# A change to a kernel

A Trainium2 kernel in raw Bass. Each change is traced through the code before it is run; then its result is given, and at the end why.

## The inputs

From the reference program:

~~~python
D_MODEL = 1024
BATCH = 1
SEQ = 256
DEPTH = 2
MIX_WIDTH = D_MODEL
RWKV_WIDTH = MIX_WIDTH // 2
HEAD_SIZE = 64
RWKV_HEADS = RWKV_WIDTH // HEAD_SIZE
DECAY_LORA = 64
AAA_LORA = 64
MV_LORA = 32
GATE_LORA = 128
RWKV_COLS = 3 * RWKV_WIDTH + DECAY_LORA + AAA_LORA + GATE_LORA
POOL_WIDTH = MIX_WIDTH - RWKV_WIDTH
POOL_WINDOWS = (2, 4, 8, 16)
POOL_GROUP = POOL_WIDTH // len(POOL_WINDOWS)
IN_COLS = RWKV_COLS + POOL_WIDTH
GN_EPS = 64e-5
NORM_EPS = 1e-6
N_KEYS = 128
N_EXPERTS = N_KEYS * N_KEYS
PEER_HEADS = 8
PEER_QDIM = 256
PEER_HALF = PEER_QDIM // 2
PEER_TOPK = 16
TOK_BLOCK = 128
N_A_LAYERS = DEPTH // 2
N_B_LAYERS = DEPTH - N_A_LAYERS
D_RNN = D_MODEL
LRU_HEADS = 4
LRU_BLOCK = D_RNN // LRU_HEADS
CONV_WIDTH = 4
LRU_C = 8.0
MLA_HEADS = 16
QK_NOPE = 64
QK_ROPE = 32
V_HEAD = 64
Q_LORA = 384
KV_LORA = 256
ROPE_THETA = 10000.0
Q_BLOCK = 128
ATTN_SCALE = 1.0 / math.sqrt(QK_NOPE + QK_ROPE)
N_EXPERTS_2 = N_KEYS * N_KEYS
PEER_HALF_2 = PEER_QDIM // 2
def setup_inputs(seed=0):
    out = dict(first_inputs(seed))
    for name, value in second_inputs(seed + 1).items():
        if name != "x":
            out[name + "_2"] = value
    return out
def setup_inputs(seed=0):
    import zlib
    import numpy as np
    out = dict(_drawn_inputs(seed))
    spreads = {}
    factors = {'ln1_g': 4.77,
     'w_up': 5.05,
     'a0': 3.014,
     'a_up': 3.254,
     'vres_down': 5.455,
     'vres_mu': 6.845,
     'vres_v0': 5.183,
     'vres_up': 5.301,
     'k_k': 43.416,
     'k_a': 4.692,
     'r_k': 3.383,
     'lnx_g': 23.485,
     'lnx_b': 21.514,
     'pool_scale': 5.471,
     'ln2_g': 3.833,
     'lnf_g': 3.636,
     'norm_mix_g_2': 2.712,
     'norm_ffn_g_2': 3.09,
     'lru_ba_2': 8.0,
     'lru_bx_2': 5.598,
     'kv_ada_b_2': 5.929,
     'kv_norm_g_2': 8.0,
     'mla_kv_latent_g_2': 7.328,
     'mla_q_latent_g_2': 8.0,
     'final_g_2': 7.761}
    for name, (base, spread) in spreads.items():
        noise = np.random.default_rng([zlib.crc32(name.encode()), seed]).standard_normal(out[name].shape)
        drawn = base * np.exp(spread * noise) if base else spread * noise
        out[name] = __import__('jax').numpy.asarray(drawn.astype(out[name].dtype))
    for name, factor in factors.items():
        out[name] = (out[name] * factor).astype(out[name].dtype)
    return out
~~~

## The kernel

This version passes the check below. Parts that the changes do not touch are left out, as marked.

~~~python
from contextlib import ExitStack, contextmanager
import numpy as np
import concourse.bass as bass
from concourse import mybir
F32 = mybir.dt.float32
F32R = mybir.dt.float32r
U32 = mybir.dt.uint32
I32 = mybir.dt.int32
ALU = mybir.AluOpType
ACT = mybir.ActivationFunctionType
AX = mybir.AxisListType
P = 128
T = 256
D = 1024
DC = D // P
TT = T // P
RW = 512
G4 = RW // P
CH = 64
NCH = T // CH
HEADS = 8
TOPK = 16
KEYS = 128
EXPERTS = KEYS * KEYS
GN_EPS = 64e-5
EPS = 1e-6
DECAY = float(np.exp(-0.5))
WINDOWS = (2, 4, 8, 16)
# ... lines 29 to 58 left out
SEGS = {}
# ... lines 60 to 63 left out
def _plan():
    n = w = 0
    for l in range(4):
        mix = [[("in0", 18), ("out0", 8)], [("in1", 19), ("out1", 8)],
# ... lines 68 to 84 left out
TAKEN = {}
_e = 0
for _name in SEGS:
    TAKEN[_name] = _e
# ... lines 89 to 98 left out
AT_TAIL, IN_NORM = 2, [0, 2, 2, 4]
FOLDS_BEFORE = [0, 0, 48, 96, 160]
# ... lines 101 to 103 left out
SMALL = {"mix0": 64, "mix1": 128, "mix2": 144, "mix3": 176}
NORMS_BEFORE = {"out0": 1, "out1": 3, "lout": 6, "wo": 8}
HSPLIT = {"ffn0": 3, "ffn1": 6, "ffn2": 9, "ffn3": 13, "wo": 11}
EB = 4
POOL_FROM, POOL_TO = 2, 4
# ... lines 109 to 115 stand in the diff
              "Z0", "X1", "XT1", "Z1", "X2", "XT2", "Gm", "Z2", "X3", "XT3", "Z3", "X4", "XT4", "Z4", "XT5",
              "XA", "U0", "RpT", "Q", "W", "Y"):
    PRODUCTS += [(_name, 0), (_name, 1)]
BY_ACT = ("At", "Bt", "Kt", "Vt", "Gm", "XA", "U0")
NTH = {p: n for n, p in enumerate(PRODUCTS)}
# ... lines 121 to 141 left out
class Seen:
    def __init__(self, eng, chain):
        self.eng, self.chain_sem, self.base, self.here = eng, chain, {}, None
    def __call__(self, sem, k=1):
# ... lines 146 to 148 left out
        else:
# ... lines 150 to 152 left out
            self.eng.wait_ge(sem, at if i is None else i * per[sem.name] + at)
# ... lines 154 to 158 left out
    def link(self, ins, sem=None):
        sem = sem or self.chain_sem
        ins.then_inc(sem, 1)
        self(sem)
# ... lines 163 to 173 left out
def build(nc, x_in_dram, w_tiles, u_tiles, v_tiles, params, consts, lora, lru_w, mla_w, mla_uv, keys_t, pool_inv,
          positions, out):
    with ExitStack() as ctx:
        def sb(name, shape, dt=F32):
            return ctx.enter_context(nc.sbuf_tensor(name, shape, dt))
        def sem(name):
            return ctx.enter_context(nc.semaphore(name))
# ... lines 181 to 185 left out
        h_hi = sb("h_hi", [P, DC, T], F32R)
        h_lo = sb("h_lo", [P, DC, T], F32R)
        par = sb("par", [P, NPAR])
        cst = sb("cst", [P, 4, P])
# ... lines 190 to 197 left out
        ps = ctx.enter_context(nc.psum_tensor("ps", [P, 8, 512], F32))
        row_sums = lambda bank: ps[:, bank:bank + 3:2, 0:1].rearrange("p t one -> p (t one)")
        rinv_all = ps[:, 2, 0:T]
        ident, ones, head_ones, iota = (cst[:, k, :] for k in range(4))
        def pcol(name):
            a, n = PCOLS[name]
            return par[:, a:a + n]
# ... lines 205 to 228 left out
        rk = carve([("A", quad), ("B", quad), ("zp", (4, T + 16)), ("rw", (15, T)), ("late", (3, D)), ("dec", quad),
                    ("d1", quad), ("Pinv", quad), ("Pprev", quad), ("kk", quad), ("kp", quad), ("tmp", quad),
                    ("Pc", quad), ("a", quad), ("gate", quad), ("K", quad), ("R", quad), ("bonus", quad), ("y", quad),
                    ("lora", (20, P)), ("masks", (NCONST, CH)), ("pa", (4, T + 16)), ("pb", (4, T + 16)),
                    ("inv", quad), ("omu", (16,)), ("hn", (3, 2 * HEADS))])
        wide = carve([("w", (DC, T))])["w"]
# ... lines 235 to 259 left out
        choice = [("s2", (P,)), ("cand", (HEADS, 256)), ("c2", (256,)), ("eq", (HEADS // 2, TOPK, TOPK)),
                  ("val", (16, TOPK)), ("idx", (16, TOPK)), ("idf", (16, TOPK)), ("cs", (HEADS, TOPK)),
                  ("ci", (HEADS, TOPK)), ("hat", (2, HEADS, TOPK)), ("hatu", (2, HEADS, TOPK)),
                  ("e", (3, HEADS, TOPK)), ("den", (2, HEADS))]
        TK_SLOT = (KEYS - -(-sum(int(np.prod(shape)) for _, shape in choice) // T)) // EB * EB
        SC_SLOT = TK_SLOT - TT * 16 * P // T
        assert SC_SLOT > STEPS + PAIRS + 2 and TK_SLOT > LATE > SC_SLOT + 2 and (LATE + 1) % EB == 0 and KEYS - LATE == GROUPS + 1
        tk = carve([("w", (DC, T)), ("keys", (16, P)), ("q", (16, T)), ("gap", (SC_SLOT * T - 8192,)),
                    ("sc", (TT, 16, P)), *choice])
# ... lines 269 to 275 stand in the diff
        quad_buf = lambda n: rk[n].rearrange("p g t -> p (g t)")
        flat_of = lambda a: arena[:, a:a + D]
        dve_bufs = [rk["late"][:, 1, :], rk["late"][:, 2, :], flat_of(at_pa), flat_of(at_pa + 4 * (T + 16))]
        first_accs = [quad_buf("a"), quad_buf("gate"), fold_bufs[1], fold_bufs[0], acc[:, :],
# ... lines 280 to 292 left out
        def chunks_of(src, k):
            return src[:, :, k * 2 * CH:(k + 1) * 2 * CH].rearrange("p g (j t) -> p j g t", j=2)
        for k, c in enumerate(pair_at):
            c.update(A=chunks_of(rk["A"], k), B=chunks_of(rk["B"], k), K=chunks_of(rk["K"], k),
                     R=chunks_of(rk["R"], k), V=chunks_of(rk["rw"][:, 8:12, :], k))
        wa_hi, wa_lo = h_hi, h_lo
# ... lines 299 to 304 stand in the diff
        hi_done = sem("hi_done")
        lo_done = sem("lo_done")
        tile_used = sem("tile_used")
        taken = sem("taken")
        par_in = sem("par_in")
        x_in = sem("x_in")
        small_in = sem("small_in")
# ... lines 312 to 316 left out
        late_folded = sem("late_folded")
        late0_folded = sem("late0_folded")
        row_turned = sem("row_turned")
# ... lines 320 to 325 left out
        eps_in = sem("eps_in")
# ... lines 327 to 334 left out
        h_up = sem("h_up")
        h_split = sem("h_split")
# ... lines 337 to 355 left out
        bonus_mm = sem("bonus_mm")
        bonus_out = sem("bonus_out")
        bonus_v = sem("bonus_v")
        bonus_b = sem("bonus_b")
        y_in = sem("y_in")
# ... lines 361 to 370 stand in the diff
        blk_copied = sem("blk_copied")
        state_out = sem("state_out")
        pool_ready = sem("pool_ready")
        pool_mm = sem("pool_mm")
        mix_ready = sem("mix_ready")
# ... lines 376 to 429 left out
        def _(sp):
            sp.dma_start(par[:, :], params).then_inc(par_in, 16)
            sp.dma_start(cst[:, :, :], consts[:, 0:4, :]).then_inc(par_in, 16)
# ... lines 433 to 437 left out
            for name, (first, count, source, s0) in SEGS.items():
                def load(n, j, k, i, name=name, source=source, s0=s0):
                    if i is None and n < RAW:
                        sp.wait_ge(folded, FIRST - RAW + n + 1)
                    elif i is None and name == "out0" and n - RAW < SEGS[name][0]:
                        sp.wait_ge(late0_folded, n - SEGS[name][0] + 16 - RAW + 1)
# ... lines 444 to 446 left out
                    if source == "w":
                        src = w_tiles[bass.ds(s0 + k, 1)].rearrange("a p n -> p (a n)")
                    elif source == "u":
                        src = u_tiles[bass.ds(s0 * KEYS + k, 1)].rearrange("a p n -> p (a n)")
                    else:
                        src = v_tiles[s0, :, bass.ds(k, 1), :].rearrange("p a n -> p (a n)")
                    sp.dma_start(raw[:, slot, :], src).then_inc(loaded[slot], 16)
# ... lines 454 to 480 left out
            for c in range(DC):
                sp.wait_ge(fin, c + 1)
                sp.dma_start(out[:, c, :], wide[:, c, :]).then_inc(out_done, 16)
            sp.wait_ge(out_done, 16 * DC)
        @block.gpsimd
        def _(pool):
            seen = Seen(pool, chains["pool"])
            def fetch_late(l):
                first, count = ADA[l]
                pool.wait_ge(gated, T // 8 * l)
                for t in range(count):
                    if t >= 2:
                        pool.wait_ge(late_folded, FOLDS_BEFORE[l] + t - 1)
                    tile = 8 * FOLD_ORDER[l][t // 8] + t % 8
                    pool.dma_start(fold_bufs[t % 2], w_tiles[first + tile]).then_inc(ada_in[t % 2], 16)
            def middle_hots(l):
# ... lines 497 to 500 left out
                for m in range(n):
                    if m >= 2:
                        pool.wait_ge(gates_t, n * l + m - 1)
                    for q in range(POOL_FROM, POOL_TO):
                        t = 8 * m + q
# ... lines 506 to 511 stand in the diff
                        pool.wait_ge(arena_free, DC)
                    else:
                        pool.wait_ge(x_new, DC * l)
                    pool.wait_ge(row_turned, TURNED[l - 1] + IN_NORM[l])
                else:
                    pool.wait_ge(folded, FIRST - 2)
                if l < 2:
                    pool.dma_start(rk["lora"], lora[l]).then_inc(small_in, 16)
                    for h in (0, CH):
# ... lines 521 to 526 stand in the diff
                    pool.dma_start(ml["posi"].bitcast(I32), positions[0:1, :].broadcast_to([P, T])).then_inc(pos_in, 16)
                    for tt in range(TT):
# ... lines 529 to 531 left out
                    pool.dma_start(arena[:, a:a + 64 * P].rearrange("p (m k) -> p m k", k=P), mla_w).then_inc(small_in, 16)
                    pool.dma_start(ml["uv"], mla_uv).then_inc(small_in, 16)
                pool.wait_ge(h_split, DC * HSPLIT[f"ffn{l}"])
# ... lines 535 to 539 left out
        def _(act):
# ... lines 541 to 548 left out
            def ahead(name):
                first = SEGS[name][0]
                upper(first, first, None, name)
                upper(first + 1, first + 1, None, name)
            def uppers_and_squares(name, then):
                first, count = SEGS[name][:2]
                for k in range(2, count):
                    upper(first + k, first + k, None, name)
                    if k >= 3:
                        act.wait_ge(taken, TAKEN[name] + k - 2)
                        square_of(k - 3)
                upper(first + count, first + count, None, then)
                for c in range(count - 3, count):
                    act.wait_ge(taken, TAKEN[name] + c + 1)
                    square_of(c)
            def project(name, take_out, then=None):
                first, count = SEGS[name][:2]
                def step(n, j, k, i):
                    upper(n, j, i, name)
                    take_out(k, j % 2).then_inc(taken, 1)
                tiles_in_loops(act, first + 2, count - 2, step)
                for k in (count - 2, count - 1):
                    act.wait_ge(tile_used, first + k + 1)
                    take_out(k, (first + k) % 2).then_inc(taken, 1)
# ... lines 573 to 576 left out
            def square_of(c):
                act.activation(wide[:, c, :], x[:, c, :], ACT.Square).then_inc(squares, 1)
            def squares_from(ready, base):
                for c in range(DC):
                    act.wait_ge(ready, base + c + 1)
                    square_of(c)
            def norm(bank=2):
                seen(sumsq)
                act.activation(root_of_row, row_sums(bank), ACT.Sqrt, scale=1.0 / D, bias=eps[:, 0:1]).then_inc(root, 1)
            def modulate(shift):
                for c in range(DC):
                    seen(normed)
                    act.activation(h_hi[:, c, :], wide[:, c, :], ACT.Identity, bias=shift[:, c:c + 1]).then_inc(h_up, 1)
# ... lines 590 to 593 left out
            def rwkv(l):
# ... lines 595 to 599 left out
                def beside(p):
# ... lines 601 to 603 left out
                    if p + s == 2:
                        act.wait_ge(taken, got + 2)
                        act.activation(rw[:, 13, :], rw[:, 13, :], ACT.Sigmoid).then_inc(lora_in, 1)
                    if 1 <= p <= 4:
                        g = p - 1
                        act.wait_ge(taken, got + s + p)
# ... lines 610 to 612 left out
                    if p == 3:
                        seen(lora_mm)
                        for g in range(G4):
                            ins = act.activation(rk["dec"][:, g, :], quarter(2, g), ACT.Sigmoid,
                                                 bias=pcol(f"w0{l}")[:, g:g + 1])
                        ins.then_inc(dec_out, 1)
                    elif p == 4:
                        for g in range(G4):
                            ins = act.activation(rk["a"][:, g, :], quarter(4, g), ACT.Sigmoid,
                                                 bias=pcol(f"a0{l}")[:, g:g + 1])
                        seen.link(ins, a_out)
                    elif p == 5:
                        for g in range(G4):
                            ins = act.activation(rk["kp"][:, g, :], rk["a"][:, g, :], ACT.Identity, bias=gain[:, g:g + 1],
                                                 scale=k_a[:, g:g + 1])
                        ins.then_inc(kp_in, 1)
                    elif p == 6:
                        if l:
                            seen(vres_mm)
                            for g in range(G4):
                                ins = act.activation(rk["R"][:, g, :], quarter(2, g), ACT.Sigmoid,
                                                     bias=pcol("vres_v0")[:, g:g + 1])
                            ins.then_inc(vres_out, 1)
                    elif p == 7:
                        seen(kk_mm)
                        act.activation(rk["hn"][:, 0, :], ps[:, 4, 0:2 * HEADS], ACT.Sqrt).then_inc(kk_root, 1)
                    elif p == 8:
                        seen(cum_ready)
                        act.activation(rk["Pc"], rk["A"], ACT.Exp, scale=-DECAY).then_inc(decays, 1)
# ... lines 642 to 644 left out
                    elif p == 10:
                        of = lambda b: b.rearrange("p g (c t) -> p (g c) t", t=CH)
                        act.wait_ge(decays, 3 * l + 2)
                        act.copy(of(rk["Pprev"])[:, :, 1:], of(rk["Pc"])[:, :, 0:CH - 1]).then_inc(decays, 1)
# ... lines 649 to 654 left out
                for k in range(count):
# ... lines 656 to 659 left out
                    if 14 <= m < 18:
                        act.wait_ge(taken, got + k)
                        act.copy(rk["zp"][:, m - 14, 16:], ps[:, n % 2, 0:T]).then_inc(taken, 1)
                    else:
                        m = min(m, 14)
                        act.activation(rw[:, m, :], ps[:, n % 2, 0:T], ACT.Identity, scale=rk["omu"][:, m:m + 1])\
# ... lines 666 to 672 stand in the diff
                chunks(l)
                seen(bonus_v)
                for g in range(G4):
# ... lines 676 to 691 stand in the diff
                    act.copy(pair_at[k][name], pair_bank(NTH[name, k] % 8)).then_inc(blk_copied, 1)
                for name in ("At", "Bt", "Kt", "Vt", "Gm", "XA", "U0"):
                    out_of(name, 0)
                    out_of(name, 1)
            def lru():
# ... lines 697 to 720 left out
                def roots_of(half):
                    seen(beta_in)
                    for c in range(4 * half, 4 * half + 4):
                        act.activation(tau[:, c, :], tau[:, c, :], ACT.Sqrt).then_inc(beta, 1)
                seen(sp_a)
                seen.link(act.activation(sp[:, 1, :], sp[:, 0, :], ACT.Exp, scale=-1.0))
                act.activation(sp[:, 1, :], sp[:, 1, :], ACT.Ln, bias=ones[:, 0:1]).then_inc(sp_b, 1)
                for k in range(count):
# ... lines 729 to 733 left out
                    act.copy(to, ps[:, n % 2, 0:T]).then_inc(taken, 1)
# ... lines 735 to 765 left out
            def attention():
                pairs = lambda v, j: v[:, 2 * j:2 * j + 2, :].rearrange("p a t -> p (a t)")
# ... lines 768 to 860 left out
            def weights(l, m):
                act.wait_ge(away_done, GROUPS * l + m + 1)
                for q in range(4):
                    t = 8 * m + 4 + q
                    ins = act.activation(hot_cols[m % 2][:, 4 + q, :], hot_cols[m % 2][:, 4 + q, :], ACT.Relu,
                                         bias=sel[:, 2, t:t + 1], scale=minus_w[:, 4 * m + q:4 * m + q + 1])
# ... lines 867 to 946 left out
        def _(dve):
            seen = Seen(dve, chains["dve"])
            link = seen.link
            tts, ts, stt, cp = dve.tensor_tensor, dve.tensor_scalar, dve.scalar_tensor_tensor, dve.tensor_copy
# ... lines 951 to 954 left out
            def ahead(name):
                first = SEGS[name][0]
                lower(first, first, name)
                lower(first + 1, first + 1, name)
# ... lines 959 to 983 left out
            def add_bias(l, groups, bank):
                bias = pcol(f"ada_b{l}")
                a, b = 8 * groups[0], 8 * groups[-1] + 8
                if a >= 48:
                    return tts(mod_kv[:, a - 48:b - 48], ps[:, bank, a:b], pcol("kv_ada_b")[:, a - 48:b - 48], ALU.add)
                return tts(mods[:, a:b], ps[:, bank, a:b], bias[:, a:b], ALU.add)
            def modulation(l, groups, bank, turned):
                dve.wait_ge(row_turned, TURNED[l - 1] + turned)
                link(add_bias(l, groups, bank), mod_ready)
# ... lines 993 to 1013 left out
            def fold_late0(count):
                for _ in range(count):
                    t = len(late0)
                    late0.append(t)
                    g, kc = divmod(t, 8)
                    place = FIRST + SEGS["in0"][1] + t
                    dve.wait_ge(loaded[place % RAW], 16 * (place // RAW + 1))
                    into, c = first_accs[4 + g], c_act[:, 0, kc:kc + 1]
                    if kc == 0:
                        link(ts(into, raw[:, place % RAW, :], c, None, ALU.mult), late0_folded)
                    else:
                        link(stt(into, raw[:, place % RAW, :], c, into, ALU.mult, ALU.add), late0_folded)
# ... lines 1026 to 1034 left out
            def fold_late(l, g, kc, i):
# ... lines 1036 to 1044 left out
                done = g * 8 + kc + 1 if i is None else i * 8 + (g * 8 + kc + 1)
# ... lines 1046 to 1080 left out
            def rwkv(l):
                rw, kk, kp, a, v = rk["rw"], rk["kk"], rk["kp"], rk["a"], rk["rw"][:, 8:12, :]
                r, k_in, tmp, d1, hn = rw[:, 0:4, :], rw[:, 4:8, :], rk["tmp"], rk["d1"], rk["hn"]
# ... lines 1084 to 1089 left out
                halves = lambda b: b.rearrange("p (b g) t -> p b (g t)", b=2)
                spread = lambda b: b.rearrange("p g t -> p (g t)").rearrange("p (a h) -> p a h", h=CH)
# ... lines 1092 to 1145 left out
                for k in range(count):
# ... lines 1147 to 1151 left out
                    if not 14 <= m < 18:
                        m = min(m, 14)
                        seen(zm_done)
                        stt(rw[:, m, 1:], ps[:, n % 2, 0:T - 1], mu[:, m:m + 1], rw[:, m, 1:], ALU.mult, ALU.add)\
                            .then_inc(taken, 1)
# ... lines 1157 to 1159 left out
                dve.wait_ge(taken, TAKEN[name] + count)
                if l == 0:
                    dve.wait_ge(row_turned, 4)
# ... lines 1163 to 1189 left out
                tts(rk["bonus"], rk["bonus"], v, ALU.mult).then_inc(bonus_v, 1)
# ... lines 1191 to 1212 left out
                def new_state(c):
                    end = rk["Pc"][:, :, c * CH + CH - 1].unsqueeze(2).broadcast_to([P, G4, CH])
                    tts(states[:, c % 2], pair_bank(NTH["W", c // 2] % 8)[:, c % 2], end, ALU.mult)\
# ... lines 1216 to 1281 stand in the diff
                got = TAKEN["lin"]
                w = lambda k, c: pcol("conv_w")[:, 8 * k + c:8 * k + c + 1]
                def conv(c):
                    dve.wait_ge(taken, got + c + 1)
                    link(ts(xc[:, c, :], rp[:, c, 0:T], w(0, c), pcol("conv_b")[:, c:c + 1], ALU.mult, ALU.add))
# ... lines 1287 to 1291 left out
                def one_less(half):
# ... lines 1293 to 1295 left out
                    stt(tau[:, some, :], lr["sq"][:, some, :], 1.0, tau[:, some, :], ALU.add, ALU.mult).then_inc(beta_in, 1)
# ... lines 1297 to 1307 left out
                tts(sp[:, 0, :], sp[:, 0, :], pcol("lam"), ALU.max).then_inc(sp_a, 1)
# ... lines 1309 to 1312 left out
                ts(sp[:, 4, :], sp[:, 2, :], 8.0, None, ALU.mult).then_inc(sp_c, 1)
# ... lines 1314 to 1332 left out
                for c in range(DC):
                    seen(gelu_out)
                    tts(wide[:, c, :], lr["gate"][:, c, :], lr["hs"][:, c, :], ALU.mult).then_inc(mix_ready, 1)
                modulation(2, [2, 3, 4, 5], 4, 6)
                split_lower()
            def attention():
                posf, ang, cos, sin, tmp = ml["posf"], ml["ang"], ml["cos"], ml["sin"], ml["tmp"]
# ... lines 1340 to 1458 left out
            def choose(l):
# ... lines 1460 to 1467 left out
                for tt in range(TT):
                    for k in range(STEPS):
                        lower(first + STEPS * tt + k, first + STEPS * tt + k, name)
                        if k < PAIRS:
                            if k % 4 == 0:
                                seen(score_out)
                            src = tk["sc"][:, tt, k, :]
# ... lines 1475 to 1513 left out
            def gates(l):
# ... lines 1515 to 1531 left out
                def gate(m):
# ... lines 1533 to 1560 left out
            def experts_out(l):
# ... lines 1562 to 1564 left out
                def lower_gated(k, s, i, j):
                    dve.wait_ge(wah, k + (1 + KEYS * l))
                    tts(by_quads(wa_lo[:, j % 4, :]), act_slot(s, i), by_quads(wa_hi[:, j % 4, :].bitcast(F32)),
                        ALU.subtract).then_inc(wal, 1)
# ... lines 1569 to 1576 left out
                else:
# ... lines 1578 to 1590 left out
                    if groups == 6:
# ... lines 1592 to 1595 left out
                        dve.wait_ge(row_turned, TURNED[l] + 1)
# ... lines 1597 to 1608 left out
                if l < 3:
                    modulation(l + 1, FOLD_ORDER[l + 1][:AT_TAIL], 1, AT_TAIL)
                for m in range(4):
                    seen(moe_t)
# ... lines 1613 to 1619 stand in the diff
                    norm(pcol("kv_g"), mod_kv[:, 8:16], mod_kv[:, 0:8], "dkv")
                    attention()
# ... lines 1622 to 1644 left out
                elif l == 3:
                    inverse_root()
                    seen(rinv_wide)
                    for c in range(DC):
                        scaled_by(wide, pcol("final_g"), c, fin)
        @block.tensor
# ... lines 1651 to 1657 stand in the diff
                    if not (TAKEN[name] == 0 and i is None and k < 2):
                        pe.wait_ge(taken, k + (TAKEN[name] - 1))
# ... lines 1660 to 1672 stand in the diff
                            ins = mm(o, lo[:, c, :], h_hi[:, c, :], start=False, stop=(c == DC - 1))
                    ins.then_inc(tile_used, 1)
                if fresh and TAKEN[name] == 0:
                    step(first, first, 0, None, True)
                    step(first + 1, first + 1, 1, None)
                    a = 2
                elif fresh:
                    step(first, first, 0, None, True)
                    a = 1
                in_loops(pe, name, a, b or count, step)
            def column_sums(src, bank, g):
                for m in range(8):
                    ins = mm(ps[:, bank, 8 * g + m:8 * g + m + 1], src[:, m * P:(m + 1) * P], ones[:, 0:1],
                             start=True, stop=True)
                ins.then_inc(row_turned, 1)
            def late_sums(l, a, b, bank):
                for turn in range(a, b):
                    column_sums(late_acc(l, turn), bank, FOLD_ORDER[l][turn])
            def row_squares(c, bank=2):
                seen(squares)
                for tt in range(TT):
                    ins = mm(ps[:, bank + 2 * tt, 0:1], wide[:, c, tt * P:(tt + 1) * P], ones[:, 0:1], start=(c == 0),
                             stop=(c == DC - 1))
                if c == DC - 1:
                    ins.then_inc(sumsq, 1)
# ... lines 1698 to 1706 stand in the diff
                    if c:
                        pe.wait_ge(squares, DC * NORMS_BEFORE[name] + c + 1)
                    for tt in range(TT):
                        ins = mm(ps[:, 2 + 2 * tt, 0:1], wide[:, c, tt * P:(tt + 1) * P], ones[:, 0:1], start=(c == 0),
# ... lines 1711 to 1713 left out
            def latent_squares(n):
                seen(lat_squares)
# ... lines 1716 to 1726 stand in the diff
                        at = tt * HEADS + 2 * g
                        ins = mm(ps[:, bank, at:at + 2], src[:, g, tt * P:(tt + 1) * P], head_ones[:, 0:P:CH],
                                 start=True, stop=True)
                return ins
            def by_head(src, bank):
# ... lines 1732 to 1739 stand in the diff
                products(name, 0, s + 2, fresh=True)
                pe.wait_ge(small_in, SMALL[f"mix{l}"])
                seen(lora_in, 2)
                for m in range(8):
                    mm(ps[:, 2 + m // 2, (m % 2) * T:(m % 2 + 1) * T], lw[:, m, :], rw[:, 12, :], start=True, stop=True)
# ... lines 1745 to 1758 left out
                by_token(rk["d1"], 4).then_inc(kk_mm, 1)
                products(name, s + 6, s + 11)
                seen(kk_inv)
                by_head(rk["y"], 4).then_inc(kk_wide, 1)
                products(name, s + 11, s + 13)
                seen(bonus_in)
                if l:
# ... lines 1766 to 1772 stand in the diff
                    pe.wait_ge(gate_out, 1)
                    for g in (2, 3):
                        column_sums(first_accs[g], 6, g)
                pe.wait_ge(taken, TAKEN[name] + SEGS[name][1])
# ... lines 1777 to 1780 left out
                def after(name, k):
                    if name in BY_ACT:
                        pe.wait_ge(blk_copied, l * len(ACT_TH) + ACT_TH[name, k])
                    else:
                        pe.wait_ge(blk_out, l * len(DVE_TH) + DVE_TH[name, k])
# ... lines 1786 to 1841 left out
                for k in both:
                    after("Gm", k)
                    product("U0", k, "XTb", "Gm")
                for k in both:
                    after("XA", k)
                    product("RpT", k, "XA", "T1T")
# ... lines 1848 to 1853 stand in the diff
                after("U0", 1)
                after("Kt", 1)
                after(*PRODUCTS[both_banks[1] - 8])
                after("Q", 1)
                for n in range(NCH):
# ... lines 1859 to 1862 left out
                    if n:
                        pe.wait_ge(state_out, l * 5 + (0, 1, 2, 4)[n])
                        new.append((c["Q"][:, j], S[n - 1]))
                        read.append((S[n - 1], c["RpT"][:, j]))
                    if n < NCH - 1:
                        of_chunk("W", k, j, new).then_inc(pe_blk, 1)
                    ins = of_chunk("Y", k, j, read)
# ... lines 1870 to 1896 stand in the diff
                    if h == 3:
                        pe.wait_ge(gates_out, 1)
                    for gate in range(2):
# ... lines 1900 to 1906 left out
                pe.wait_ge(small_in, SMALL["mix2"])
# ... lines 1908 to 2007 left out
            def peer(l):
# ... lines 2009 to 2031 left out
                def gate(m):
# ... lines 2033 to 2066 left out
                if l < 3:
                    tiles_in_loops(pe, first + 1, BELOW - 1, lambda n, j, k, i: step(n, j, k + 1, i))
                    pe.wait_ge(late_folded, FOLDS_BEFORE[l + 1] + 8)
# ... lines 2070 to 2074 left out
                if l < 3:
                    pe.wait_ge(late_folded, FOLDS_BEFORE[l + 2])
# ... lines 2077 to 2091 left out
            for l in range(4):
# ... lines 2093 to 2095 left out
                if l == 0:
                    for g in range(2):
                        pe.wait_ge(folded, 8 * g + 8)
                        column_sums(first_accs[g], 5, g)
                if l < 2:
                    rwkv(l)
                elif l == 2:
                    lru()
# ... lines 2104 to 2112 stand in the diff
                        row_squares(c)
                    spread_rows()
# ... lines 2115 to 2137 left out
def _layout(i):
# ... lines 2139 to 2162 left out
    for n, src in (("conv_b", "lru_conv_b_2"), ("ba", "lru_ba_2"), ("bx", "lru_bx_2"), ("lam", "lru_lambda_2")):
# ... lines 2164 to 2216 left out
    inv = np.stack([1.0 / np.minimum(pos, f(win)) for win in WINDOWS]).astype(f)
    inv = np.broadcast_to(inv, (P, 4, T))
# ... lines 2219 to 2233 left out
~~~

## The check

Each version is built for the chip and then run in the instruction-level simulator with its race detector on. The run must end, and the outputs must be finite and agree with the reference within bounds. A version can fail by a data race, a semaphore race, a deadlock, NaN or inf, wrong values, a read of memory that it has not written, or a refusal by the build. The simulator fills memory that was never written with NaN and refuses most reads of bytes that still belong to an earlier tile.

## Change 1, to the kernel above

~~~diff
--- before.py
+++ after.py
@@ -109,7 +109,7 @@
 GATE_BANKS = [4, 6]
 GROUPS = T // 8
 LRU_BANKS = [2, 4, 6, 2]
-POOL_BANKS = [6, 7, 2, 3]
+POOL_BANK = 4
 NCONST = 14
 PRODUCTS = []
 for _name in ("LT", "L", "L2T", "T1T", "T2T", "At", "Bt", "Kt", "Vt",
@@ -269,7 +269,7 @@
         sum_sb = carve([("gap", (24 * D,)), ("sum", (TT, D))])["sum"]
         oh1 = sb("oh1", [P, 2, 4, P])
         by_row = sb("by_row", [P, 2 * TT])
-        eps = sb("eps", [P, 1])
+        eps = sb("eps", [P, 2])
         root_of_row, rinv_of_row = by_row[:, 0:TT], by_row[:, TT:2 * TT]
         oh2 = sb("oh2", [P, 2, 4, P])
         fold_bufs = [v[:, :, :, :].rearrange("p a q k -> p (a q k)") for v in (oh1, oh2)]
@@ -299,6 +299,9 @@
         def hot_rows(l, m):
             return acc[:, :].rearrange("p (q k) -> p q k", q=8)
         hot_cols = [v[:, :, :, :].rearrange("p a q k -> p (a q) k") for v in (oh1, oh2)]
+        pa, pb = (v[:, :, :, :].rearrange("p a q k -> p (a q k)").rearrange("p (g t) -> p g t", g=G4) for v in (oh1, oh2))
+        def pooled_sums(g):
+            return ps[:, POOL_BANK + g // 2, (g % 2) * T:(g % 2 + 1) * T]
         def pair_bank(bank):
             return ps[:, bank, :].rearrange("p (j g k) -> p j g k", j=2, g=G4)
         loaded = [sem(f"loaded{k}") for k in range(RAW)]
@@ -361,10 +364,10 @@
         mean_mm = sem("mean_mm")
         var_in = sem("var_in")
         var_mm = sem("var_mm")
-        var_out = sem("var_out")
+        centred = sem("centred")
+        gate_gained = sem("gate_gained")
+        gate_bonus = sem("gate_bonus")
         var_root = sem("var_root")
-        var_inv = sem("var_inv")
-        var_wide = sem("var_wide")
         blocks_in = sem("blocks_in")
         pe_blk = sem("pe_blk")
         blk_out = sem("blk_out")
@@ -506,6 +509,30 @@
                         ins = pool.tensor_scalar(hot_cols[m % 2][:, q, :], iota, sel[:, 1, t:t + 1], sel[:, 2, t:t + 1],
                                                  ALU.is_equal, ALU.mult)
                     ins.then_inc(pooled, 1)
+            def moving_averages(l):
+                zp, inv = rk["zp"], rk["inv"]
+                pool.wait_ge(taken, TAKEN[f"in{l}"] + SEGS[f"in{l}"][1])
+                pool.wait_ge(small_in, SMALL[f"mix{l}"])
+                if l == 0:
+                    pool.wait_ge(row_turned, 4)
+                else:
+                    pool.wait_ge(late_folded, FOLDS_BEFORE[l + 1])
+                for k in range(4):
+                    dst, back = (pa, pb)[k % 2], WINDOWS[k] // 2
+                    if k == 0:
+                        seen.link(pool.tensor_tensor(dst, zp[:, :, 16:], zp[:, :, 16 - back:16 + T - back], ALU.add))
+                    else:
+                        src = (pb, pa)[k % 2]
+                        pool.tensor_copy(dst[:, k:, 0:back], src[:, k:, 0:back])
+                        seen.link(pool.tensor_tensor(dst[:, k:, back:], src[:, k:, back:], src[:, k:, 0:T - back], ALU.add))
+                for a, b in enumerate((pa, pb)):
+                    ins = pool.tensor_tensor(b[:, a::2, :], b[:, a::2, :], inv[:, a::2, :], ALU.mult)
+                seen.link(ins)
+                for a, b in enumerate((pa, pb)):
+                    ins = pool.tensor_tensor(b[:, a::2, :], b[:, a::2, :], zp[:, a::2, 16:], ALU.subtract)
+                ins.then_inc(pool_ready, 1)
+                seen(bonus_b)
+                pool.tensor_tensor(rk["bonus"], rk["bonus"], rk["gate"], ALU.mult).then_inc(gate_bonus, 1)
             for l in range(4):
                 if l:
                     if l == 2:
@@ -521,6 +548,7 @@
                         pool.dma_start(rk["masks"][h:h + CH], consts[h:h + CH, 0:NCONST, h:h + CH])\
                             .then_inc(small_in, 16)
                     pool.dma_start(rk["inv"], pool_inv).then_inc(small_in, 16)
+                    moving_averages(l)
                 elif l == 2:
                     pool.dma_start(lr["wts"], lru_w).then_inc(small_in, 16)
                 else:
@@ -666,7 +694,7 @@
                             .then_inc(zm_done, 1)
                     beside(k - s)
                 pairs = lambda b: b.rearrange("p (b g) t -> p b (g t)", b=2)
-                seen(bonus_mm)
+                seen(bonus_mm, 2)
                 act.copy(pairs(rk["bonus"]), ps[:, 2:4, :]).then_inc(bonus_out, 1)
                 if not l:
                     act.copy(v_first[:, :, :], rw[:, 8:12, :])
@@ -676,16 +704,27 @@
                     ins = act.activation(rk["bonus"][:, g, :], rk["bonus"][:, g, :], ACT.Identity,
                                          bias=pcol(f"lnx_b{l}")[:, g:g + 1])
                 ins.then_inc(bonus_b, 1)
+                act.preload_act_table(ACT.Sqrt)
                 ahead(f"out{l}")
-                seen(var_out)
-                act.activation(rk["hn"][:, 1, :], rk["hn"][:, 0, :], ACT.Sqrt).then_inc(var_root, 1)
+                seen(gate_bonus)
+                for g in range(G4):
+                    ins = act.activation(rk["gate"][:, g, :], rk["gate"][:, g, :], ACT.Identity,
+                                         scale=pcol(f"lnx_g{l}")[:, g:g + 1])
+                ins.then_inc(gate_gained, 1)
+                seen(pool_mm)
+                for g in range(G4):
+                    act.activation(h_hi[:, 4 + g, :], pooled_sums(g), ACT.Identity,
+                                   scale=pcol(f"pool_scale{l}")[:, g:g + 1]).then_inc(h_up, 1)
+                for b in range(2):
+                    seen(centred)
+                    act.activation(pairs(rk["tmp"])[:, b], pairs(rk["y"])[:, b], ACT.Square).then_inc(var_in, 1)
+                for b in range(2):
+                    seen(var_mm)
+                    act.activation(pairs(rk["tmp"])[:, b], ps[:, 2 + b, :], ACT.Sqrt, scale=1.0 / 64, bias=eps[:, 1:2])\
+                        .then_inc(var_root, 1)
                 for c in range(G4):
                     seen(mix_ready)
                     act.copy(h_hi[:, c, :], wide[:, c, :]).then_inc(h_up, 1)
-                seen(pool_mm)
-                for g in range(G4):
-                    act.activation(h_hi[:, 4 + g, :], ps[:, POOL_BANKS[g], 0:T], ACT.Identity,
-                                   scale=pcol(f"pool_scale{l}")[:, g:g + 1]).then_inc(h_up, 1)
             def chunks(l):
                 def out_of(name, k):
                     act.wait_ge(pe_blk, l * PAIR_STEPS + NTH[name, k] + 1)
@@ -1216,66 +1255,49 @@
                         .then_inc(state_out, 1)
                 def read_out(k):
                     cp(chunks_of(rk["y"], k), pair_bank(NTH["Y", k] % 8)).then_inc(state_out, 1)
-                fold_late0(3 if l == 0 else 0)
+                y, bonus = halves(rk["y"]), halves(rk["bonus"])
                 sums = l * PAIR_STEPS + NTH["W", 0]
+                fold_late0(1 if l == 0 else 0)
                 dve.wait_ge(pe_blk, sums + 1)
                 new_state(0)
+                fold_late0(1 if l == 0 else 0)
                 dve.wait_ge(pe_blk, sums + 2)
                 new_state(1)
+                fold_late0(1 if l == 0 else 0)
                 dve.wait_ge(pe_blk, sums + 3)
                 read_out(0)
                 dve.wait_ge(pe_blk, sums + 4)
                 new_state(2)
+                ahead(f"out{l}")
                 dve.wait_ge(pe_blk, sums + 5)
                 read_out(1)
-                y, pa, pb, zp, inv = rk["y"], rk["pa"], rk["pb"], rk["zp"], rk["inv"]
-                def window(k):
-                    dst, back = (pa, pb)[k % 2], WINDOWS[k] // 2
-                    src = zp if k == 0 else (pb, pa)[k % 2]
-                    link(tts(dst[:, k:, 16:], src[:, k:, 16:], src[:, k:, 16 - back:16 + T - back], ALU.add))
-                ahead(f"out{l}")
-                dve.memset(pa[:, :, 0:16], 0.0)
-                link(dve.memset(pb[:, :, 0:16], 0.0))
-                window(0)
-                seen(mean_mm)
-                link(stt(halves(y), ps[:, 2:4, :], -1.0 / 64, halves(y), ALU.mult, ALU.add))
-                tts(tmp, y, y, ALU.mult).then_inc(var_in, 1)
-                window(1)
-                seen(var_mm)
-                ts(hn[:, 0, :], ps[:, 0, 0:2 * HEADS], 1.0 / 64, GN_EPS, ALU.mult, ALU.add).then_inc(var_out, 1)
-                window(2)
-                seen(var_root)
-                link(dve.reciprocal(hn[:, 2, :], hn[:, 1, :]))
-                cp(spread(d1), hn[:, 2, :].unsqueeze(2).broadcast_to([P, 2 * HEADS, CH])).then_inc(var_inv, 1)
-                window(3)
-                for b in (pa, pb):
-                    a = 0 if b is pa else 1
-                    ins = tts(b[:, a::2, 16:], b[:, a::2, 16:], inv[:, a::2, :], ALU.mult)
+                for b in range(2):
+                    seen(mean_mm)
+                    stt(y[:, b], ps[:, 2 + b, :], -1.0 / 64, y[:, b], ALU.mult, ALU.add).then_inc(centred, 1)
+                for g in range(G4):
+                    seen(h_up)
+                    stt(h_lo[:, 4 + g, :], pooled_sums(g), pcol(f"pool_scale{l}")[:, g:g + 1],
+                        h_hi[:, 4 + g, :].bitcast(F32), ALU.mult, ALU.subtract).then_inc(h_split, 1)
+                seen(gate_gained)
+                for b in range(2):
+                    seen(var_in)
+                    ins = tts(y[:, b], y[:, b], halves(rk["gate"])[:, b], ALU.mult)
                 link(ins)
-                for b in (pa, pb):
-                    a = 0 if b is pa else 1
-                    ins = tts(b[:, a::2, 16:], b[:, a::2, 16:], zp[:, a::2, 16:], ALU.subtract)
-                ins.then_inc(pool_ready, 1)
-                seen(var_wide)
-                link(tts(halves(y), halves(y), ps[:, 4:6, :], ALU.mult))
-                seen(bonus_b)
-                for g in range(G4):
-                    ins = stt(y[:, g, :], y[:, g, :], pcol(f"lnx_g{l}")[:, g:g + 1], rk["bonus"][:, g, :], ALU.mult, ALU.add)
-                link(ins)
-                if l == 0:
-                    dve.wait_ge(row_turned, 6)
-                    add_bias(0, [4, 5], 1)
-                else:
-                    modulation(1, [2, 3, 4, 5], 1, 6)
-                for g in range(G4):
-                    tts(wide[:, g, :], y[:, g, :], rk["gate"][:, g, :], ALU.mult).then_inc(mix_ready, 1)
+                seen(gate_bonus)
+                for b in range(2):
+                    seen(var_root)
+                    link(dve.reciprocal(halves(tmp)[:, b], halves(tmp)[:, b]))
+                    link(tts(y[:, b], y[:, b], halves(tmp)[:, b], ALU.mult))
+                    for g in (2 * b, 2 * b + 1):
+                        tts(wide[:, g, :], rk["y"][:, g, :], rk["bonus"][:, g, :], ALU.add).then_inc(mix_ready, 1)
                 for c in range(G4):
                     seen(h_up)
                     tts(h_lo[:, c, :], wide[:, c, :], h_hi[:, c, :].bitcast(F32), ALU.subtract).then_inc(h_split, 1)
-                for g in range(G4):
-                    seen(h_up)
-                    stt(h_lo[:, 4 + g, :], ps[:, POOL_BANKS[g], 0:T], pcol(f"pool_scale{l}")[:, g:g + 1],
-                        h_hi[:, 4 + g, :].bitcast(F32), ALU.mult, ALU.subtract).then_inc(h_split, 1)
+                if l == 0:
+                    dve.wait_ge(row_turned, 6)
+                    add_bias(0, [4, 5], 6)
+                else:
+                    modulation(1, [2, 3, 4, 5], 6, 6)
             def lru():
                 rp, xc, ig, tau, sp = (lr[n] for n in ("rp", "xc", "ig", "tau", "sp"))
                 first, count = SEGS["lin"][:2]
@@ -1613,7 +1635,8 @@
                     for c in range(2):
                         stt(x[:, 2 * m + c, :], ps[:, [6, 7, 0, 1][m], c * T:(c + 1) * T], g2[:, 2 * m + c:2 * m + c + 1],
                                   x[:, 2 * m + c, :], ALU.mult, ALU.add).then_inc(x_new, 1)
-            dve.memset(eps[:, :], EPS).then_inc(eps_in, 1)
+            dve.memset(eps[:, 1:2], GN_EPS)
+            dve.memset(eps[:, 0:1], EPS).then_inc(eps_in, 1)
             dve.wait_ge(par_in, 32)
             for l in range(4):
                 if l == 3:
@@ -1651,7 +1674,7 @@
         def _(pe):
             seen = Seen(pe, None)
             mm = pe.matmul
-            def products(name, a=0, b=None, fresh=False):
+            def products(name, a=0, b=None, fresh=False, chunks=range(DC), midway=None):
                 first, count = SEGS[name][:2]
                 def step(n, j, k, i, fresh=False):
                     pe.wait_ge(lo_done if fresh else hi_done, n + 1)
@@ -1660,13 +1683,15 @@
                     o = ps[:, j % 2, 0:T]
                     hi = t_hi[:, j % SPL, :].rearrange("p (c m) -> p c m", c=DC)
                     lo = t_lo[:, j % SPL, :].rearrange("p (c m) -> p c m", c=DC)
-                    for c in range(DC):
+                    for m, c in enumerate(chunks):
                         if fresh:
+                            if midway and m == DC // 2:
+                                midway()
                             seen(h_split)
-                        mm(o, hi[:, c, :], h_hi[:, c, :], start=(c == 0), stop=False)
+                        mm(o, hi[:, c, :], h_hi[:, c, :], start=(m == 0), stop=False)
                         mm(o, hi[:, c, :], h_lo[:, c, :], start=False, stop=False)
                         if fresh:
-                            ins = mm(o, lo[:, c, :], h_hi[:, c, :], start=False, stop=(c == DC - 1))
+                            ins = mm(o, lo[:, c, :], h_hi[:, c, :], start=False, stop=(m == DC - 1))
                     if not fresh:
                         pe.wait_ge(lo_done, n + 1)
                         for c in range(DC):
@@ -1698,9 +1723,11 @@
             def spread_rows():
                 seen(rinv_rows)
                 for tt in range(TT):
-                    ins = mm(ps[:, 2, tt * P:(tt + 1) * P], rinv_of_row[:, tt:tt + 1].broadcast_to([P, P]), ident,
-                             start=True, stop=True)
+                    ins = pe.transpose(ps[:, 2, tt * P:(tt + 1) * P], rinv_of_row[:, tt:tt + 1].broadcast_to([P, P]), ident)
                 ins.then_inc(rinv_wide, 1)
+            def keep_clock(n, bank):
+                for _ in range(n):
+                    mm(ps[:, bank, 0:T], ident, cst[:, 0:2, :].rearrange("p a k -> p (a k)"), start=True, stop=True)
             def squares_of_out(name):
                 seen(squares_added)
                 for c in (0, 6, 7):
@@ -1716,11 +1743,12 @@
                 for c in range(n):
                     ins = mm(ps[:, 2, 0:T], ones, ml["sq"][:, c, :], start=(c == 0), stop=(c == n - 1))
                 ins.then_inc(lat_sums, 1)
-            def head_sum(src, bank):
+            def head_sum(src, bank, done, ready=None):
                 for b in range(2):
-                    ins = mm(ps[:, bank + b, :], head_ones, src[:, 2 * b:2 * b + 2, :].rearrange("p g t -> p (g t)"),
-                             start=True, stop=True)
-                return ins
+                    if ready:
+                        seen(ready)
+                    mm(ps[:, bank + b, :], head_ones, src[:, 2 * b:2 * b + 2, :].rearrange("p g t -> p (g t)"),
+                       start=True, stop=True).then_inc(done, 1)
             def by_token(src, bank):
                 for g in range(G4):
                     for tt in range(TT):
@@ -1732,8 +1760,8 @@
                 wide_of = src.rearrange("p g t -> p (g t)").rearrange("p (a c) -> p a c", c=P)
                 for g in range(G4):
                     for tt in range(TT):
-                        ins = mm(ps[:, bank + g // 2, (g % 2) * T + tt * P:(g % 2) * T + (tt + 1) * P],
-                                 wide_of[:, tt * G4 + g, :], ident, start=True, stop=True)
+                        ins = pe.transpose(ps[:, bank + g // 2, (g % 2) * T + tt * P:(g % 2) * T + (tt + 1) * P],
+                                           wide_of[:, tt * G4 + g, :], ident)
                 return ins
             def rwkv(l):
                 rw, lw, name, s = rk["rw"], rk["lora"], f"in{l}", 2 + l
@@ -1766,7 +1794,7 @@
                     pe.wait_ge(vres_out, 1)
                 else:
                     pe.wait_ge(dec_out, 1)
-                head_sum(rk["tmp"], 2).then_inc(bonus_mm, 1)
+                head_sum(rk["tmp"], 2, bonus_mm)
                 products(name, s + 13)
                 if l == 0:
                     pe.wait_ge(mid_folded, 16)
@@ -1848,6 +1876,12 @@
                 for k in both:
                     after("Bt", k)
                     product("Q", k, "XA", "Bt")
+                after("RpT", 1)
+                seen(pool_ready)
+                for g in range(G4):
+                    src = pa if g % 2 == 0 else pb
+                    ins = mm(pooled_sums(g), lw[:, 16 + g, :], src[:, g, :], start=True, stop=True)
+                ins.then_inc(pool_mm, 1)
                 S = [states[:, c % 2] for c in range(3)]
                 both_banks = NTH["W", 0], NTH["Y", 1]
                 after(*PRODUCTS[both_banks[0] - 8])
@@ -1870,27 +1904,15 @@
                     if j:
                         ins.then_inc(pe_blk, 1)
                 pe.wait_ge(state_out, l * 5 + 5)
-                head_sum(rk["y"], 2).then_inc(mean_mm, 1)
+                head_sum(rk["y"], 2, mean_mm)
+                head_sum(rk["tmp"], 2, var_mm, var_in)
+            def sums_between(l):
                 if l == 0:
                     pe.wait_ge(late0_folded, 16)
-                    column_sums(first_accs[4], 1, 4)
+                    column_sums(first_accs[4], 6, 4)
+                    column_sums(first_accs[5], 6, 5)
                 else:
-                    late_sums(1, AT_TAIL, 4, 1)
-                seen(var_in)
-                by_token(rk["tmp"], 0).then_inc(var_mm, 1)
-                if l == 0:
-                    column_sums(first_accs[5], 1, 5)
-                else:
-                    late_sums(1, 4, 5, 1)
-                seen(var_inv)
-                by_head(rk["d1"], 4).then_inc(var_wide, 1)
-                if l:
-                    late_sums(1, 5, 6, 1)
-                seen(pool_ready)
-                for g in range(G4):
-                    src = rk["pa"] if g % 2 == 0 else rk["pb"]
-                    ins = mm(ps[:, POOL_BANKS[g], 0:T], lw[:, 16 + g, :], src[:, g, 16:], start=True, stop=True)
-                ins.then_inc(pool_mm, 1)
+                    late_sums(1, AT_TAIL, 6, 6)
             def lru():
                 def head_gates(h):
                     seen(xc_ready, 2)
@@ -2104,9 +2126,14 @@
                 else:
                     attention()
                 name = ("out0", "out1", "lout", "wo")[l]
-                products(name, fresh=True)
+                if l < 2:
+                    products(name, fresh=True, chunks=(4, 5, 6, 7, 0, 1, 2, 3), midway=lambda: sums_between(l))
+                else:
+                    products(name, fresh=True)
                 squares_of_out(name)
+                keep_clock(1, 7)
                 spread_rows()
+                keep_clock(3, 7)
                 peer(l)
                 if l % 2:
                     for c in range(DC):
~~~

### Trace

**Step 1. The hunks.**
- `POOL_BANKS` (6, 7, 2, 3) becomes `POOL_BANK = 4`, and `pooled_sums(g)` packs two groups per bank.
- `eps` grows to two columns, and `pa`/`pb` become views of `oh1`/`oh2`, which are also `fold_bufs` and `hot_cols`.
- Semaphores: `var_out`, `var_inv`, `var_wide` go; `centred`, `gate_gained`, `gate_bonus` come.
- Pool gains `moving_averages` and the bonus-gate product.
- ACT: `seen(bonus_mm, 2)`, a Sqrt preload, gate gain, pooled `h_hi` first, squares, full-width Sqrt.
- DVE: the window code is removed, the pooled `h_lo` comes first, the bias moves to bank 6.
- PE: chunk order 4..7, 0..3 with `midway`, transposes, `keep_clock` on bank 7, `head_sum` incrementing per half, pooled matmuls before W.

**Step 2. Space and views.** `oh1` is [P,2,4,128], 1024 words, and the view is 4 × 256 = 1024. The shape fits. `eps` grows by 4 bytes.

**Step 3. Are `oh1`/`oh2` free when Pool writes them?** In layer 0, `first_accs[2]` and `[3]` are `fold_bufs[1]` and `[0]`. PE's `column_sums(first_accs[g], 6, g)` for g = 2, 3 brings `row_turned` to 4, and Pool has `pool.wait_ge(row_turned, 4)`. In layer 1 Pool waits `late_folded` at `FOLDS_BEFORE[2]` = 48, so the last fold has read its buffer. PE itself waits for that count inside `peer(0)`, so it is reached. The next Pool writer, `middle_hots`, waits for `h_split` of the ffn, which lies behind PE's read of `pa`/`pb`.

**Step 4. The window sums.** k=0: `pa[t] = z[t] + z[t-1]`, read through the pad of `zp`. k=1, back 2: columns 0..1 are copied, the rest add `pa[t-2]`; the old code added zeros there, so the values agree. k=2 writes `pa[:, 2:]` from `pb`, back 4. k=3 writes `pb[:, 3:]` from `pa`, back 8. Groups 0 and 2 end in `pa`, 1 and 3 in `pb`, matching `b[:, a::2, :]` and PE's `src`. Each add is linked. The unlinked copy is ahead of it in the queue; the Trainium skill says ScalarE, VectorE and GpSimd queues are strict FIFO, each Pool core serves its own partitions, and an instruction completes only when all eight cores have, so the add's increment covers the copy. The writer of the pad of `zp` is left out. SBUF operands only, legal for Pool.

**Step 5. Bank of the pooled sums.** There are 30 names, two products each. XA is 48, 49 (banks 0, 1); U0 50, 51 (2, 3); RpT 52, 53 (4, 5); Q 54, 55 (6, 7); W 56, 57 (0, 1); Y 58, 59 (2, 3). Banks 4 and 5 are free once `after("RpT", 1)` passes, and W and Y do not touch them. PE's new writes are ordered.

**Step 6. Mean and variance.** PE writes mean halves to banks 2, 3 after `state_out` 5. DVE reads bank 2+b and increments `centred`; ACT squares into `tmp` half b and increments `var_in`; PE's `head_sum(rk["tmp"], 2, var_mm, var_in)` rewrites bank 2+b; ACT reads it after `var_mm`. The b=0 and b=1 rounds use different banks. DVE's in-place `y*gate` waits for `var_in`, so ACT's read of y is over.

**Step 7. The value.** The old result is (y·rstd·g + bonus + b)·gate. The new one is y·(gate·g)·rstd + (bonus + b)·gate. Pool multiplies the unscaled gate and then increments `gate_bonus`; ACT scales the gate only after that. The algebra agrees. `eps[:, 1:2]` holds 64e-5 and the Sqrt scale is 1/64.

**Step 8. h order.** ACT increments `h_up` for chunks 4..7 first, then 0..3. DVE splits in that order, and PE's `chunks=(4,5,6,7,0,1,2,3)` consumes it, with start at m=0 and stop at m=7. Totals per layer are still 8.

**Step 9. Deadlock?** PE waits `pool_ready` before W; Pool needs `taken`, `small_in` and `row_turned` 4, all earlier, and increments `pool_ready` before waiting on `bonus_b`. DVE's earlier `ahead` needs ACT's uppers, and ACT reaches them after U0 and the Pool-independent `bonus_b`. `midway` waits `late0_folded` 16; the three folds still precede `ahead`. No cycle shows.

**Step 10. Bank 6 and bank 7.** `sums_between` writes bank 6 after `after("Q", 1)`; DVE reads it after `row_turned`. Later writes in `peer` lie behind later DVE splits. `keep_clock` writes bank 7, which nothing reads before it is rewritten; the attention and LRU readers of bank 7 are left out in part.

**Step 11. Two readers of one pooled bank.** Question: do ACT and DVE share a bank while both read the pooled sums? ACT runs `act.activation(h_hi[:, 4 + g, :], pooled_sums(g), ...).then_inc(h_up, 1)` for g = 0..3. DVE runs `seen(h_up)` and then `stt(h_lo[:, 4 + g, :], pooled_sums(g), ...)`.
- g=0 is bank 4 columns 0..255; g=1 is bank 4 columns 256..511; g=2 and 3 are bank 5.
- After ACT's g=0, `h_up` rises by 1. DVE may start g=0 on bank 4, while ACT goes straight to g=1, also on bank 4. Nothing makes ACT wait for DVE, and DVE has waited only for the first increment.
- g=2 and g=3 repeat this on bank 5.

Before the change the banks were 6, 7, 2, 3, so ACT's next group was always in another bank. The PSUM page of the Trainium skill states that two engines on one bank and quadrant collide even read against read and on disjoint columns.

**Step 12. Does it overlap in time?** ACT must first do the two uppers, four gate gains and then the pooled reads. DVE needs the lowers behind those uppers, `read_out(1)` and two centring steps. The two arrive at similar times, and DVE waiting on `h_up` makes the overlap direct. No earlier wait separates them.

**Step 13. Remaining places.** The transposes are fp32 into fp32 PSUM against `ident`. `preload_act_table` is a builder call whose behaviour is not shown.

**Step 14. Weighing.** Sums, semaphore counts and buffer reuse close. The one access left open is the ACT and DVE reading of bank 4 (and 5) with no order. It is the forecast fault, reported as a PSUM bank conflict; the doubt is whether the detector counts two reads. Should it not, the version is expected to pass.

Verdict before the run: it fails with a data race (chance of passing: 45 in 100).

### Result

The version failed with a data race.

~~~text
PsumBankConflict: PSUM bank conflict (core 0): DVE READ(ps) and the earlier Activation READ(ps) both use PSUM bank 4, partitions 0-31, and nothing orders them: the earlier instruction is Activation instruction #113 and engine DVE is only synchronized with Activation instructions through #112.
Prior Instruction I-2048 : ACT Activation out=[dt.float32r@h_hi_set+1280:[[2048, 128], [1, 256]]] in=[dt.float32@ps_set+2304:[[4096, 128], [1, 256]], 0, dt.float32@par_set+316:[[481, 128], [1, 1]], 0] func=ActivationFunctionType.Identity  update:S[h_up]++1
Current Instruction I-7699 : DVE TensorScalarPtr wait:S[h_up]>=9 out=[dt.float32r@h_lo_set+1024:[[2048, 128], [1, 256]]] in=[dt.float32@ps_set+2048:[[4096, 128], [1, 256]], dt.float32@par_set+315:[[481, 128], [1, 1]], dt.float32@h_hi_set+1024:[[2048, 128], [1, 256]]] op0=AluOpType.mult reverse0=False op1=AluOpType.subtract reverse1=False apply_transpose=False is_tensor_scalar_addr=False is_scalar_tensor_tensor=True is_tensor_tensor_scan=False negate_second_output=False  update:S[h_split]++1
~~~

## Trying a fix

Step 11 found it. Instruction #113, I-2048, is the ACT read of group 1 at ps+2304. I-7699 is the DVE read of group 0 at ps+2048, let through at h_up 9. Both lie in bank 4. DVE must wait for both ACT reads of each bank, bank 5 included.

~~~diff
--- before.py
+++ after.py
@@ -1276,5 +1276,6 @@
                     stt(y[:, b], ps[:, 2 + b, :], -1.0 / 64, y[:, b], ALU.mult, ALU.add).then_inc(centred, 1)
                 for g in range(G4):
-                    seen(h_up)
+                    if g % 2 == 0:
+                        seen(h_up, 2)
                     stt(h_lo[:, 4 + g, :], pooled_sums(g), pcol(f"pool_scale{l}")[:, g:g + 1],
                         h_hi[:, 4 + g, :].bitcast(F32), ALU.mult, ALU.subtract).then_inc(h_split, 1)
~~~

DVE now waits for h_up 10 before groups 0 and 1, and for 12 before groups 2 and 3, so ACT has left each bank when DVE enters it. The total stays four and the later wait for 13 is unchanged. ACT waits for nothing from DVE between its four reads, so no cycle arises. The remaining risk is a second fault further on, in the transposes, keep_clock or the reuse of oh1 and oh2. Chance of passing: 77 in 100.

The patched version passed the check.

The run confirms that waiting for both ACT reads of a bank removes the conflict, and that no second fault stops the simulator; the patched version was not run on a chip. The patch cures the fault with a real order on banks 4 and 5. It gives up the overlap of DVE's read of group 0 or 2 with ACT's read of the next group. Packing the groups over alternate banks instead was not tried.

## Why change 1 failed

The PSUM page of the Trainium skill gives the deciding rule: two engines on one bank and quadrant conflict, read against read and disjoint columns included. Before the change each pooled group had its own bank, so one `h_up` per group was enough.

The page measured wrong data and status 1004, so on a chip the results would be at risk whenever the two reads overlap. Whether they would overlap here was not run.

The trace in hindsight. The forecast of a PSUM bank conflict was right, and step 11 decided it.

Step 12's "The two arrive at similar times" is a guess, and the report needed only the missing order. Step 14's doubt "whether the detector counts two reads" is settled: it does. Steps 4 and 10 left points on unprinted lines (the pad of `zp`, bank 7 readers), and step 13 an unshown builder call (`preload_act_table`). The patched version keeps those lines and passes the simulator. No second fault showed.

To carry over. When a change packs two results into one PSUM bank, recheck every per-result semaphore: any two accesses that different engines make to that bank in one 32-partition quadrant must be ordered, one way or the other, even when both only read and their columns are disjoint. Either the second engine waits until the first has made all its reads of the bank, as in the patch, or the first engine waits for the second before its next read there.
